# A change to a kernel

A Trainium2 kernel in Tile for eight cores. Each change is traced through the code before it is run; then its result is given, and at the end why.

## The inputs

From the reference program:

~~~python
D_MODEL = 1024
BATCH = 1
SEQ = 256
DEPTH = 1
DEC_BATCH = 1
DEC_SEQ = 1024
PAST_LEN = 128
N_META = 16
GRID_W = 64
HEAD_DIM = 64
ATTN_WIDTH = D_MODEL // 2
N_Q_HEADS = ATTN_WIDTH // HEAD_DIM
N_KV_HEADS = N_Q_HEADS // 4
Q_PER_KV = N_Q_HEADS // N_KV_HEADS
KV_WIDTH = N_KV_HEADS * HEAD_DIM
FOURIER_WIDTH = D_MODEL // 2
N_FOURIER_GROUPS = 4
FOURIER_GROUP = FOURIER_WIDTH // N_FOURIER_GROUPS
D_FF = -(-(8 * D_MODEL) // (3 * 256)) * 256
IN_WIDTH = ATTN_WIDTH + 2 * KV_WIDTH + FOURIER_WIDTH + 2 * D_MODEL
ROPE_AXIS_DIM = HEAD_DIM // 2
ROPE_THETA = 10000.0
Q_BLOCK = 128
EPS = 1e-6
kernel_name = "hybrid_fnet_gqa_axial_rope_encoder"
_drawn_inputs = setup_float32
def setup_float32(seed: int = 0) -> dict:
    key = jax.random.key(0)
    ks = jax.random.split(key, 14)
    def w(k, shape, fan_in, extra=1.0):
        return jax.random.normal(k, shape, jnp.float32) * (fan_in ** -0.5) * extra
    def gain(k, shape):
        return 1.0 + 0.02 * jax.random.normal(k, shape, jnp.float32)
    return {
        "x_prompt": jax.random.normal(ks[0], (BATCH, SEQ, D_MODEL), jnp.float32),
        "x_sample": jax.random.normal(ks[1], (DEC_BATCH, DEC_SEQ, D_MODEL), jnp.float32),
        "meta_tokens": jax.random.normal(ks[2], (N_META, D_MODEL), jnp.float32),
        "norm_mix_g": gain(ks[3], (DEPTH, D_MODEL)),
        "w_in": w(ks[4], (DEPTH, D_MODEL, IN_WIDTH), D_MODEL),
        "q_norm_g": gain(ks[5], (DEPTH, HEAD_DIM)),
        "k_norm_g": gain(ks[6], (DEPTH, HEAD_DIM)),
        "w_attn_o": w(ks[7], (DEPTH, ATTN_WIDTH, D_MODEL), ATTN_WIDTH),
        "w_four_o": w(ks[8], (DEPTH, FOURIER_WIDTH, D_MODEL), FOURIER_WIDTH),
        "w_out": w(ks[9], (DEPTH, D_MODEL, D_MODEL), D_MODEL),
        "norm_ffn_g": gain(ks[10], (DEPTH, D_MODEL)),
        "w_ffn_in": w(ks[11], (DEPTH, D_MODEL, 2 * D_FF), D_MODEL),
        "w_ffn_out": w(ks[12], (DEPTH, D_FF, D_MODEL), D_FF),
        "final_norm_g": gain(ks[13], (D_MODEL,)),
    }
def setup_float32(seed=0):
    import zlib
    import numpy as np
    out = dict(_drawn_inputs(seed))
    spreads = {}
    factors = {'norm_mix_g': 6.827,
     'q_norm_g': 8.0,
     'k_norm_g': 8.0,
     'norm_ffn_g': 4.168,
     'final_norm_g': 2.739}
    for name, (base, spread) in spreads.items():
        noise = np.random.default_rng([zlib.crc32(name.encode()), seed]).standard_normal(out[name].shape)
        drawn = base * np.exp(spread * noise) if base else spread * noise
        out[name] = __import__('jax').numpy.asarray(drawn.astype(out[name].dtype))
    for name, factor in factors.items():
        out[name] = (out[name] * factor).astype(out[name].dtype)
    return out
def setup_inputs():
    return {k: jnp.asarray(v).astype(jnp.bfloat16) for k, v in setup_float32(0).items()}
~~~

## The kernel

This version passes the check below. Parts that the changes do not touch are left out, as marked.

~~~python
import numpy as np
import ml_dtypes
from concourse import mybir
import concourse.bass as bass
from concourse.libnrt import PhysicalAddress, get_dma_mask_from_physical, logical_to_physical_core_id
A8 = ("core_a", "core_b", "hbm")
BF = mybir.dt.bfloat16
F16 = mybir.dt.float16
F32 = mybir.dt.float32
ACT = mybir.ActivationFunctionType
ALU = mybir.AluOpType
AX = mybir.AxisListType
NT = 160
NX = 176
GROUPS = [list(range(8))]
def input_shard_spec():
    return {"x_sample": (None, A8, None), "x_prompt": (None, A8, None), "w_ffn_out": (None, "hbm", None)}
def _consts():
    bf = ml_dtypes.bfloat16
    ident = np.eye(128)
    ones = np.ones((128, 128))
    blk = np.kron(np.eye(2), np.ones((64, 64)))
    cb = np.concatenate([ident, ones, blk], 1).astype(bf)
    d = np.arange(128)
    perm = np.zeros((128, 128))
# ... lines 26 to 31 left out
    rope = np.zeros((8, 128, 2, NX))
# ... lines 33 to 58 left out
def peer(arm, rank):
    lg = arm.logical - arm.logical % 8 + rank
    phys = logical_to_physical_core_id(lg, arm.node_id_4 & 1, trn_type="TRN2")
    pa = PhysicalAddress.from_phys(phys)
    return dict(pid=pa.pnc, routing_id=pa.rid, dma_engine_mask=get_dma_mask_from_physical(arm.pa.phys, phys))
def chunks(n, c):
    return [(i, min(c, n - i)) for i in range(0, n, c)]
def kernel(tc, ins, outs):
# ... lines 67 to 75 left out
    ET = mybir.EngineType
    PE, V, A, G, SP = nc.tensor, nc.vector, nc.scalar, nc.gpsimd, nc.sync
    NA = 96
    NB = 64
    from contextlib import ExitStack
    with ExitStack() as es:
        cp = es.enter_context(tc.tile_pool(name="cp", bufs=1))
        wk = es.enter_context(tc.tile_pool(name="wk", bufs=2))
        pp = es.enter_context(tc.tile_pool(name="pp", bufs=1, space=bass.MemoryType.PSUM))
        wp = es.enter_context(tc.tile_pool(name="wp", bufs=1))
        es.enter_context(tc.manual_schedule(engines={ET.PE, ET.DVE, ET.Activation, ET.Pool, ET.SP}))
        def pA(shape, dt=F32, name="pa", tag="A"):
            return pp.tile(shape, dt, name=name, tag=tag, bufs=2)
        xs = cp.tile([128, 1024], BF, name="xs", tag="xs")
        xp = cp.tile([48, 1024], BF, name="xp", tag="xp")
        cb = cp.tile([128, 3, 128], BF, name="cb")
        cf = cp.tile([128, 5, 128], F16, name="cf")
        gal = cp.tile([32, 128], BF, name="gal")
        V.memset(gal[:], 0.0)
        wz = wk.tile([128, 256], BF, name="wz", bufs=1)
        V.memset(wz[:], 0.0)
        def warm(n):
            pw = pA([128, 256], F32, "pw", "A")
            for _ in range(n):
                PE.matmul(pw[:], lhsT=wz[:, 0:128], rhs=wz[:], start=True, stop=True)
        warm(14)
        SP.dma_start(out=xs[:], in_=ins["x_sample"][0])
        A.dma_start(out=xp[0:32], in_=ins["x_prompt"][0])
        A.dma_start(out=xp[32:48], in_=ins["meta_tokens"][:, :])
        SP.dma_start(out=cb[:], in_=cb_d[:, :].rearrange("p (a b) -> p a b", a=3))
        SP.dma_start(out=cf[:], in_=cf_d[:, :].rearrange("p (a b) -> p a b", a=5))
        for i, nm in enumerate(("norm_mix_g", "norm_ffn_g", "final_norm_g")):
            a = ins[nm][0] if nm != "final_norm_g" else ins[nm]
            G.dma_start(out=gal[8 * i:8 * i + 8], in_=a.rearrange("(k p) -> k p", p=128))
        A.preload_act_table_set("natural_log_exp_and_others")
        ident = cb[:, 0, :]
        ones = cb[:, 1, :]
        blk = cb[:, 2, :]
        perm = cf[:, 0, :]
        identh = cf[:, 3, :]
        swap = cf[:, 4, :]
        w_in = ins["w_in"][0].rearrange("(k p) f -> p k f", p=128)
        w_kv = wp.tile([128, 8, 256], BF, name="w_kv")
        SP.dma_start(out=w_kv[:], in_=w_in[:, :, 512:768])
        for i, nm in enumerate(("q_norm_g", "k_norm_g")):
            SP.dma_start(out=gal[24 + i:25 + i].rearrange("o (h d) -> o h d", h=2), in_=ins[nm][:, :].unsqueeze(1).to_broadcast([1, 2, 64]))
        w_q = wp.tile([128, 8, 512], BF, name="w_q", tag="ring", bufs=7)
        SP.dma_start(out=w_q[:], in_=w_in[:, :, 0:512])
        rope = cp.tile([128, 2, NX], F16, name="rope")
        SP.dma_start(out=rope[:], in_=rope_d[bass.ds(pid, 1)].squeeze(0))
        w_f = wp.tile([128, 8, 512], BF, name="w_f", tag="late2")
        SP.dma_start(out=w_f[:], in_=w_in[:, :, 768:1280])
        eps = cp.tile([128, 1], F32, name="eps")
        V.memset(eps[:], 1e-6)
        mh = cp.tile([128, 2], F32, name="mh")
        V.memset(mh[:], -0.5)
        onef = cp.tile([128, 128], F32, name="onef")
        G.memset(onef[:], 1.0)
        idf = cp.tile([128, 128], F32, name="idf")
        kk = cp.tile([128, 2, NX], F16, name="kk")
        vs = cp.tile([128, 128], BF, name="vs")
        vp = cp.tile([32, 128], BF, name="vp")
        fs = cp.tile([128, 512], BF, name="fs")
        fp = cp.tile([32, 512], BF, name="fp")
        vfm = cp.tile([16, 640], BF, name="vfm")
        kA = cp.tile([128, 8, 2, NT], F16, name="kA", tag="kA")
        vA = cp.tile([128, 8, 128], BF, name="vA")
        vP = cp.tile([32, 8, 128], BF, name="vP")
        fA = cp.tile([128, 8, 512], BF, name="fA", tag="fA")
        fP = cp.tile([32, 8, 512], BF, name="fP", tag="fP")
        vQ = cp.tile([128, 2, 128], BF, name="vQ")
        fQ = cp.tile([128, 2, 512], BF, name="fQ")
        sqd = wk.tile([128, 1024], BF, name="sqd", tag="P")
        sqe = wk.tile([48, 1024], BF, name="sqe", tag="P")
        ssx = cp.tile([128, 2], F32, name="ssx")
        rx = cp.tile([128, 2], F32, name="rx")
        xn = cp.tile([128, 1024], F16, name="xn", tag="xn")
        xpn = cp.tile([48, 1024], F16, name="xpn", tag="xpn")
        V.memset(ssx[:], 1.0)
        A.activation(sqd[:], xs[:], ACT.Square, accum_out=ssx[:, 0:1])
        V.scalar_tensor_tensor(out=sqe[:], in0=xp[:], scalar=1.0, in1=xp[:], op0=ALU.mult, op1=ALU.mult, accum_out=ssx[0:48, 1:2])
        V.tensor_scalar(out=rx[:], in0=ssx[:], scalar1=1.0 / 1024, scalar2=1e-6, op0=ALU.mult, op1=ALU.add)
        G.tensor_tensor(out=rx[:], in0=rx[:], in1=mh[:], op=ALU.pow)
        xT = cp.tile([128, 8, NX], BF, name="xT", tag="xT")
        for hf in range(2):
            ptx = pA([128, 4, 256], BF, "ptx", "S")
            for k in range(4):
                kx = 4 * hf + k
                PE.transpose(ptx[:, k, 0:128], xs[:, kx * 128:(kx + 1) * 128], ident)
                PE.transpose(ptx[:, k, 128:176], xp[:, kx * 128:(kx + 1) * 128], ident[0:48, 0:48])
            A.copy(out=xT[:, 4 * hf:4 * hf + 4], in_=ptx[:, :, 0:NX])
        warm(4)
        g = cp.tile([128, 32], F32, name="g")
        gb = cp.tile([128, 2], F16, name="gb")
        ptg = pA([128, 32], BF, "ptg", "S")
        PE.transpose(ptg[:], gal[:], ident[0:32, 0:32])
        V.tensor_scalar(out=xn[:, 0:512], in0=xs[:, 0:512], scalar1=rx[:, 0:1], scalar2=None, op0=ALU.mult)
        V.tensor_scalar(out=xpn[:, 0:512], in0=xp[:, 0:512], scalar1=rx[0:48, 1:2], scalar2=None, op0=ALU.mult)
        V.tensor_copy(out=g[:], in_=ptg[:])
        V.tensor_scalar(out=xn[:, 512:1024], in0=xs[:, 512:1024], scalar1=rx[:, 0:1], scalar2=None, op0=ALU.mult)
        V.tensor_scalar(out=xpn[:, 512:1024], in0=xp[:, 512:1024], scalar1=rx[0:48, 1:2], scalar2=None, op0=ALU.mult)
        hT = cp.tile([128, 8, NX], F16, name="hT")
        for q in range(4):
            pth = pA([128, 2, 256], F16, "pth", "AT"[q % 2])
            for k in range(2):
                kx = 2 * q + k
                PE.transpose(pth[:, k, 0:128], xn[:, kx * 128:(kx + 1) * 128], identh)
                PE.transpose(pth[:, k, 128:176], xpn[:, kx * 128:(kx + 1) * 128], identh[0:48, 0:48])
            A.activation(hT[:, 2 * q, :], pth[:, 0, 0:NX], ACT.Copy, scale=g[:, 2 * q:2 * q + 1])
            V.tensor_scalar(out=hT[:, 2 * q + 1, :], in0=pth[:, 1, 0:NX], scalar1=g[:, 2 * q + 1:2 * q + 2], scalar2=None, op0=ALU.mult)
        gpm = cp.tile([128, 2], F32, name="gpm")
        V.tensor_copy(out=gb[:], in_=ptg[:, 24:26])
        pgp = pA([128, 2], F32, "pgp", "S")
        qT = cp.tile([128, 4, NT], F16, name="qT")
        ropeg = cp.tile([128, 2, 2, NX], F16, name="ropeg")
        class Rope:
            def __init__(s, src, nb, width, gi, out, tg):
                s.src, s.nb, s.w, s.gi, s.out, s.tg = src, nb, width, gi, out, tg
                t = lambda dt, n: wk.tile([128, nb, width], dt, name=n + "%d" % nb, bufs=1)
                s.sq, s.rs = t(BF, "sqk"), t(F32, "rsk")
                s.qn, s.t1, s.t2 = t(F16, "qn"), t(F32, "t1"), t(F32, "t2")
            def tab(s, i):
                return ropeg[:, s.gi, i, 0:s.w].unsqueeze(1).to_broadcast([128, s.nb, s.w])
            def a_sq(s):
                A.activation(s.sq[:], s.src, ACT.Square)
            def p_sum(s):
                s.ps = pA([128, s.nb, s.w], F32, "psn", s.tg)
                PE.matmul(s.ps[:], lhsT=blk, rhs=s.sq[:], start=True, stop=True)
            def a_rs(s):
                A.activation(s.rs[:], s.ps[:], ACT.Ln, bias=eps[:], scale=1.0 / 64)
                A.activation(s.rs[:], s.rs[:], ACT.Exp, scale=-0.5)
            def v_qn(s):
                V.tensor_tensor(out=s.qn[:], in0=s.src, in1=s.rs[:], op=ALU.mult)
                G.tensor_tensor(out=s.t1[:], in0=s.qn[:], in1=s.tab(0), op=ALU.mult)
            def p_perm(s):
                s.pr = pA([128, s.nb, s.w], F32, "psr", s.tg)
                PE.matmul(s.pr[:], lhsT=perm, rhs=s.qn[:], start=True, stop=True)
            def v_out(s):
                V.tensor_tensor(out=s.t2[:], in0=s.pr[:], in1=s.tab(1), op=ALU.mult)
                V.tensor_tensor(out=s.out, in0=s.t1[:], in1=s.t2[:], op=ALU.add)
        cc_cm = tc.collective(replica_groups=GROUPS, shared_outs=[kA[:], vA[:], vP[:], fA[:], fP[:]], sems=5)
        cc = cc_cm.__enter__()
        w_g = [wp.tile([128, 8, 512], BF, name="w_g%d" % i, tag="ring", bufs=7) for i in range(4)]
        tg = cp.tile([128, 16, NT], BF, name="tg")
        def gates(m0, mn):
            pg = pA([128, 3, NT], F32, "pg", "A")
            for m in range(mn):
                mm = m0 + m
                for k in range(8):
                    PE.matmul(pg[:, m, :], lhsT=w_g[mm // 4][:, k, (mm % 4) * 128:(mm % 4) * 128 + 128], rhs=hT[:, k, 0:NT], start=(k == 0), stop=(k == 7))
            return lambda: A.activation(tg[:, m0:m0 + mn, :], pg[:, 0:mn, :], ACT.Tanh, scale=0.5)
        oT = cp.tile([128, 4, NT], BF, name="oT")
        mm_ = cp.tile([128, 2, 4], F32, name="mm_")
        smS = cp.tile([128, 2, 4, 16], F32, name="smS")
        S, P, PM, PT, st, TT = {}, {}, {}, {}, {}, {}
        def pe_s(p):
            for h in (2 * p, 2 * p + 1):
                S[h] = pA([128, 1024], F32, "S", "S")
            for c in range(2):
                for lo in range(2):
                    PE.matmul(S[2 * p + lo][:, c * 512:c * 512 + 512], lhsT=qT[64 * lo:64 * lo + 64, p, 0:128], rhs=kA[64 * lo:64 * lo + 64, c * 4:c * 4 + 4, (p // 2) ^ lo, 0:128], start=True, stop=True)
        def v_max(h):
            st[h] = wk.tile([128, 8], F32, name="st", bufs=4)
            V.reduce_max(st[h][:, 0:1], S[h][:], axis=AX.X)
            V.tensor_scalar(out=st[h][:, 1:2], in0=st[h][:, 0:1], scalar1=mm_[:, h % 2, h // 2:h // 2 + 1], scalar2=-0.125, op0=ALU.max, op1=ALU.mult)
        def a_exp(h):
            kv, b = h // 4, h % 4
            if b == 0:
                PT[kv] = wk.tile([128, 8, 4, 128], BF, name="PT", bufs=1)
                PM[kv] = wk.tile([128, 4, 16], BF, name="PM")
            P[h] = wk.tile([128, 1024], BF, name="P")
            A.activation(P[h][:], S[h][:], ACT.Exp, bias=st[h][:, 1:2], scale=0.125, accum_out=st[h][:, 2:3])
            A.activation(PM[kv][:, b, :], smS[:, h % 2, h // 2, :], ACT.Exp, bias=st[h][:, 1:2], scale=0.125, accum_out=st[h][:, 3:4])
        def v_norm(h):
            kv, b = h // 4, h % 4
            V.tensor_tensor(out=st[h][:, 4:5], in0=st[h][:, 2:3], in1=st[h][:, 3:4], op=ALU.add)
            V.reciprocal(out=st[h][:, 5:6], in_=st[h][:, 4:5])
            V.tensor_scalar(out=P[h][:], in0=P[h][:], scalar1=st[h][:, 5:6], scalar2=None, op0=ALU.mult)
            G.tensor_scalar(out=PM[kv][:, b, :], in0=PM[kv][:, b, :], scalar1=st[h][:, 5:6], scalar2=None, op0=ALU.mult)
        def pe_t(h):
            TT[h] = pA([128, 8, 128], BF, "TT", "T")
            for c in range(8):
                PE.transpose(TT[h][:, c, :], P[h][:, c * 128:c * 128 + 128], ident)
        def ev_t(h, act):
            kv, b = h // 4, h % 4
            if act:
                A.copy(out=PT[kv][:, 4:8, b, :], in_=TT[h][:, 4:8, :])
            else:
                V.tensor_copy(out=PT[kv][:, 0:4, b, :], in_=TT[h][:, 0:4, :])
        PTm = {}
        def pv_m(kv):
            pm = pA([16, 4, 128], BF, "pm", "T")
            for b in range(4):
                PE.transpose(pm[:, b, :], PM[kv][:, b, :], ident)
            PTm[kv] = wk.tile([16, 4, 128], BF, name="PTm")
            A.copy(out=PTm[kv][:], in_=pm[:])
        def pv_out(kv):
            lo = 64 * kv
            po = pA([128, 2, 128], F32, "po", "A" if kv == 0 else "S")
            for c in range(8):
                for l in range(2):
                    PE.matmul(po[64 * l:64 * l + 64], lhsT=vA[:, c, lo:lo + 64], rhs=PT[kv][:, c].rearrange("p (b l) q -> p l b q", l=2)[:, l], start=(c == 0), stop=False)
            for l in range(2):
                PE.matmul(po[64 * l:64 * l + 64], lhsT=vfm[:, lo:lo + 64], rhs=PTm[kv][:].rearrange("p (b l) q -> p l b q", l=2)[:, l], start=False, stop=True)
            A.copy(out=oT[:, 2 * kv:2 * kv + 2, 0:128], in_=po[:])
        pk = pA([128, 1, NX], F32, "pk", "A")
        for k in range(8):
            PE.matmul(pk[:, 0, :], lhsT=w_kv[:, k, 0:128], rhs=hT[:, k, :], start=(k == 0), stop=(k == 7))
        PE.matmul(pgp[:], lhsT=perm, rhs=gb[:], start=True, stop=True)
        V.tensor_copy(out=gpm[:], in_=pgp[:])
        for i in (1, 0):
            G.tensor_scalar(out=ropeg[:, i, 0, :], in0=rope[:, 0, :], scalar1=g[:, 24 + i:25 + i], scalar2=None, op0=ALU.mult)
            G.tensor_scalar(out=ropeg[:, i, 1, :], in0=rope[:, 1, :], scalar1=gpm[:, i:i + 1], scalar2=None, op0=ALU.mult)
        G.tensor_copy(out=idf[:], in_=ident)
        def q_block(p, b2, b):
            for k in range(8):
                PE.matmul(p[:, b2, :], lhsT=w_q[:, k, 128 * b:128 * b + 128], rhs=hT[:, k, 0:NT], start=(k == 0), stop=(k == 7))
        rk = Rope(pk[:], 1, NX, 1, kk[:, 0:1, :], "T")
        rk.a_sq()
        pv = pA([128, 2, 512], F32, "pv", "S")
        for i, (t0, tn) in enumerate(((0, 128), (128, 48))):
            for k in range(8):
                PE.matmul(pv[0:tn, i, 0:128], lhsT=hT[:, k, t0:t0 + tn], rhs=w_kv[:, k, 128:256], start=(k == 0), stop=(k == 7))
            if i == 0:
                rk.p_sum()
        rk.a_rs()
        rk.v_qn()
        A.copy(out=vs[:], in_=pv[:, 0, 0:128])
        A.copy(out=vp[:], in_=pv[0:32, 1, 0:128])
        A.copy(out=vfm[:, 0:128], in_=pv[32:48, 1, 0:128])
        pq0 = pA([128, 2, NT], F32, "pq", "A")
        q_block(pq0, 0, 0)
        rk.p_perm()
        q_block(pq0, 1, 1)
        rk.v_out()
        psw = pA([128, NX], F32, "psw", "T")
        PE.matmul(psw[:], lhsT=swap, rhs=kk[:, 0, :], start=True, stop=True)
        V.tensor_copy(out=kk[:, 1, :], in_=psw[:])
        RP = "R p f -> S p R f"
        i0 = cc.remote_dma_broadcast_einops(kA[:], kk[:, :, 0:NT], remote_sem=cc.sems[0], repeat="R p a f -> S p R a f")
        i1 = cc.remote_dma_broadcast_einops(vA[:], vs[:], remote_sem=cc.sems[1], repeat=RP)
        i2 = cc.remote_dma_broadcast_einops(vP[:], vp[:], remote_sem=cc.sems[2], repeat=RP)
        for s_, n_, d_ in zip(cc.sems, (i0, i1, i2), (kA, vA, vP)):
            cc.wait_inc(s_, n_, acquire=[d_[:]])
        css = cp.tile([128, 8, 256], F16, name="css", tag="css")
        G.memset(w_g[0][0:1, 0, 0:2], 0.0)
        for i in range(4):
            SP.dma_start(out=w_g[i][:], in_=w_in[:, :, 1280 + 512 * i:1792 + 512 * i])
        SP.dma_start(out=css[:], in_=css_d[bass.ds(pid, 1)].squeeze(0))
        csm = cp.tile([16, 320], F16, name="csm")
        SP.dma_start(out=csm[:], in_=csm_d[bass.ds(pid, 1)].squeeze(0))
        csp = cp.tile([128, 2, 64], F16, name="csp")
        SP.dma_start(out=csp[:], in_=csp_d[bass.ds(pid, 1)].squeeze(0))
        def pe_sm(kv):
            for lo in range(2):
                sm = pA([128, 2, 16], F32, "sm", "T")
                for j in range(2):
                    PE.matmul(sm[:, j, :], lhsT=qT[64 * lo:64 * lo + 64, 2 * kv + j, 0:128], rhs=kk[64 * lo:64 * lo + 64, kv ^ lo, 160:176], start=True, stop=True)
                V.reduce_max(mm_[:, lo, 2 * kv:2 * kv + 2], sm[:], axis=AX.X)
                V.tensor_copy(out=smS[:, lo, 2 * kv:2 * kv + 2], in_=sm[:])
        r0 = Rope(pq0[:], 2, NT, 0, qT[:, 0:2, :], "T")
        r0.a_sq()
        pq1 = pA([128, 2, NT], F32, "pq", "A")
        q_block(pq1, 0, 2)
        r0.p_sum()
        r0.a_rs()
        q_block(pq1, 1, 3)
        r0.v_qn()
        pf0 = pA([128, 512], F32, "pf", "S")
        for k in range(8):
            PE.matmul(pf0[:], lhsT=hT[:, k, 0:128], rhs=w_f[:, k, :], start=(k == 0), stop=(k == 7))
            if k == 1:
                r0.p_perm()
        r0.v_out()
        r1 = Rope(pq1[:], 2, NT, 0, qT[:, 2:4, :], "T")
        r1.a_sq()
        A.copy(out=fs[:], in_=pf0[:])
        r1.p_sum()
        pf1 = pA([128, 256], F32, "pf", "A")
        for k in range(8):
            for l in range(2):
                PE.matmul(pf1[64 * l:64 * l + 48], lhsT=hT[:, k, 128:176], rhs=w_f[:, k, 256 * l:256 * l + 256], start=(k == 0), stop=(k == 7))
        pe_sm(0)
        pe_s(0)
        r1.a_rs()
        v_max(0)
        a_exp(0)
        for l in range(2):
            A.copy(out=fp[:, 256 * l:256 * l + 256], in_=pf1[64 * l:64 * l + 32])
            A.copy(out=vfm[:, 128 + 256 * l:384 + 256 * l], in_=pf1[64 * l + 32:64 * l + 48])
        r1.v_qn()
        r1.p_perm()
        v_max(1)
        r1.v_out()
        i3 = cc.remote_dma_broadcast_einops(fA[:], fs[:], remote_sem=cc.sems[3], repeat=RP)
        i4 = cc.remote_dma_broadcast_einops(fP[:], fp[:], remote_sem=cc.sems[4], repeat=RP)
        w_aof = wp.tile([128, 2, 4, 1024], BF, name="w_aof", tag="late1")
# ... lines 373 to 375 left out
        for s_, n_, d_ in zip(cc.sems[3:], (i3, i4), (fA, fP)):
            cc.wait_inc(s_, n_, acquire=[d_[:]])
        cc_cm.__exit__(None, None, None)
        qP = cp.tile([128, 4, 32], F16, name="qP")
        for kv in range(2):
            for lo in range(2):
                A.dma_start(out=qP[64 * kv:64 * kv + 64].rearrange("p (bb l) q -> p bb l q", l=2)[:, :, lo, :], in_=qT[64 * lo:64 * lo + 64, 2 * kv:2 * kv + 2, 128:160])
        for a in range(4):
            SP.dma_start(out=vQ[32 * a:32 * a + 32, :, :], in_=vP[:].rearrange("p (b a) f -> p b a f", a=4)[:, :, a, :])
        SP.dma_start(out=w_aof[:, 0], in_=ins["w_attn_o"][0].rearrange("(k p) f -> p k f", p=128))
        SP.dma_start(out=w_aof[:, 1], in_=ins["w_four_o"][0].rearrange("(k p) f -> p k f", p=128))
        for a in range(4):
            SP.dma_start(out=fQ[32 * a:32 * a + 32, :, :], in_=fP[:].rearrange("p (b a) f -> p b a f", a=4)[:, :, a, :])
        w_o = wp.tile([128, 8, 1024], BF, name="w_o", tag="late2")
        SP.dma_start(out=w_o[:], in_=ins["w_out"][0].rearrange("(k p) f -> p k f", p=128))
        yT = cp.tile([128, 4, NT], BF, name="yT")
        def fourier_a(j):
            fc = slice(128 * j, 128 * j + 128)
            pf = pA([128, 320], F32, "pfo", "A")
            for c in range(8):
                PE.matmul(pf[:, 0:256], lhsT=fA[:, c, fc], rhs=css[:, c, :], start=(c == 0), stop=False)
            PE.matmul(pf[:, 0:256], lhsT=vfm[:, 128 + 128 * j:256 + 128 * j], rhs=csm[:, 0:256], start=False, stop=True)
            for c in range(2):
                PE.matmul(pf[:, 256:320], lhsT=fQ[:, c, fc], rhs=csp[:, c, :], start=(c == 0), stop=False)
            PE.matmul(pf[:, 256:320], lhsT=vfm[:, 128 + 128 * j:256 + 128 * j], rhs=csm[:, 256:320], start=False, stop=True)
            ab = wk.tile([128, 320], BF, name="ab")
            V.tensor_copy(out=ab[:], in_=pf[:])
            return ab
        def fourier_b(j, ab):
            py = pA([128, NT], F32, "py", "T")
            PE.matmul(py[:, 0:128], lhsT=cf[:, 1, :], rhs=ab[:, 0:128], start=True, stop=False)
            PE.matmul(py[:, 0:128], lhsT=cf[:, 2, :], rhs=ab[:, 128:256], start=False, stop=True)
            PE.matmul(py[:, 128:160], lhsT=cf[:, 1, :], rhs=ab[:, 256:288], start=True, stop=False)
            PE.matmul(py[:, 128:160], lhsT=cf[:, 2, :], rhs=ab[:, 288:320], start=False, stop=True)
            V.tensor_copy(out=yT[:, j, :], in_=py[:])
        class Prompt:
            def __init__(s, kv):
                s.kv, s.lo = kv, 64 * kv
            def s1(s):
                lo = s.lo
                s.S = pA([128, 272], F32, "Sp", "S")
                lq = qP[lo:lo + 64].rearrange("p b q -> p (b q)")
                PE.matmul(s.S[:, 0:256], lhsT=lq, rhs=kA[lo:lo + 64, :, 0, 128:160], start=True, stop=True)
                PE.matmul(s.S[:, 256:272], lhsT=lq, rhs=kk[lo:lo + 64, 0, 160:176], start=True, stop=True)
                s.st = wk.tile([128, 8], F32, name="st", bufs=4)
                V.reduce_max(s.st[:, 0:1], s.S[:], axis=AX.X)
                V.tensor_scalar(out=s.st[:, 1:2], in0=s.st[:, 0:1], scalar1=-0.125, scalar2=None, op0=ALU.mult)
                s.P = wk.tile([128, 272], BF, name="Pp")
                A.activation(s.P[:], s.S[:], ACT.Exp, bias=s.st[:, 1:2], scale=0.125, accum_out=s.st[:, 2:3])
            def s2(s):
                V.reciprocal(out=s.st[:, 3:4], in_=s.st[:, 2:3])
                V.tensor_scalar(out=s.P[:], in0=s.P[:], scalar1=s.st[:, 3:4], scalar2=None, op0=ALU.mult)
                T = pA([128, 3, 128], BF, "Tp", "T")
                PE.transpose(T[:, 0, :], s.P[:, 0:128], ident)
                PE.transpose(T[:, 1, :], s.P[:, 128:256], ident)
                PE.transpose(T[0:16, 2, :], s.P[:, 256:272], ident)
                s.PT = wk.tile([128, 3, 128], BF, name="PTp")
                A.copy(out=s.PT[:, 0:2], in_=T[:, 0:2])
                A.copy(out=s.PT[0:16, 2], in_=T[0:16, 2])
            def s3(s):
                lo = s.lo
                po = pA([128, 2, 32], F32, "pop", "S")
                for c in range(3):
                    for l in range(2):
                        if c < 2:
                            PE.matmul(po[64 * l:64 * l + 64], lhsT=vQ[:, c, lo:lo + 64], rhs=s.PT[:, c, :].rearrange("p (b l q) -> p l b q", l=2, b=2)[:, l], start=(c == 0), stop=False)
                        else:
                            PE.matmul(po[64 * l:64 * l + 64], lhsT=vfm[:, lo:lo + 64], rhs=s.PT[0:16, 2, :].rearrange("p (b l q) -> p l b q", l=2, b=2)[:, l], start=False, stop=True)
                A.copy(out=oT[:, 2 * s.kv:2 * s.kv + 2, 128:160], in_=po[:])
        pr0, pr1 = Prompt(0), Prompt(1)
        for p in range(4):
            a, b = 2 * p, 2 * p + 1
            if p:
                v_max(a)
                ev_t(a - 1, True)
                a_exp(a)
                v_max(b)
                ev_t(a - 1, False)
            if p == 2:
                pv_m(0)
                pv_out(0)
            ta = gates(4 * p, 2)
            v_norm(a)
            a_exp(b)
            pe_t(a)
            if p == 0:
                pe_sm(1)
            ta()
            ta = gates(4 * p + 2, 2)
            if p < 3:
                pe_s(p + 1)
            v_norm(b)
            ta()
            ev_t(a, True)
            ev_t(a, False)
            if p == 3:
                pr0.s1()
                ab0 = fourier_a(0)
            pe_t(b)
        ev_t(7, True)
        ev_t(7, False)
        pr1.s1()
        ab1 = fourier_a(1)
        pr0.s2()
        pv_m(1)
        fourier_b(0, ab0)
        ab2 = fourier_a(2)
        pr1.s2()
        pv_out(1)
        fourier_b(1, ab1)
        pr0.s3()
        ab3 = fourier_a(3)
        pr1.s3()
        fourier_b(2, ab2)
        mg = cp.tile([128, 8, NT], BF, name="mg", tag="mg")
        for i, (m0, mn) in enumerate(chunks(8, 3)):
# ... lines 492 to 497 left out
            if i == 0:
                fourier_b(3, ab3)
            for m in range(mn):
                cs = slice((m0 + m) * 128, (m0 + m) * 128 + 128)
                for k in range(4):
                    PE.matmul(pb_[:, m, :], lhsT=w_fo[:, k, cs], rhs=yT[:, k, :], start=(k == 0), stop=(k == 3))
            t1 = wk.tile([128, 3, NT], BF, name="g1")
            t2 = wk.tile([128, 3, NT], BF, name="g2")
# ... lines 506 to 510 left out
        CH = chunks(11, 2)
        wfi = []
        for j, (m0, mn) in enumerate(CH):
            t = wp.tile([128, 2, 8, 256], BF, name="wfi", tag="ring", bufs=7)
# ... lines 515 to 519 left out
        for j in range(4):
            t = wp.tile([128, 11, 256], BF, name="wf2", tag="ring", bufs=7)
            SP.dma_start(out=t[:], in_=w_f2[:, :, 256 * j:256 * j + 256])
            wf2.append(t)
        x2 = cp.tile([128, 8, NT], F32, name="x2")
        xg2 = cp.tile([128, 8, NT], BF, name="xg2", tag="css")
        sq2 = cp.tile([128, 8, NT], BF, name="sq2", tag="xn")
        px = [pA([128, 3, NT], F32, "px", t) for t in "TSS"]
        CX = chunks(8, 3)
# ... lines 529 to 537 left out
        xr = cp.tile([128, 8, NT], BF, name="xr")
        rr2 = cp.tile([128, 2, NT], F32, name="rr2")
        rt2 = cp.tile([128, 2], F32, name="rt2")
        dg = cp.tile([128, NT], F32, name="dg", tag="dg")
        rcv = {}
        pball = cp.tile([128, 1280], BF, name="pball", tag="kA")
        pb = {}
        for ph, n in ((0, NA), (1, NB)):
            for hf in range(2):
                rcv[ph, hf] = cp.tile([128, 4, n], BF, name="rcv%d%d" % (ph, hf))
                o_ = ph * 768 + hf * 4 * n
                pb[ph, hf] = pball[:, o_:o_ + 4 * n].rearrange("p (m t) -> p m t", m=4)
        acts = cp.tile([128, 11, 2, NT], BF, name="acts", tag="fA")
        def to_partner(cc, dst, src, sem):
            for arm in tc.SwitchCoreId([ET.Pool], n=256):
                p = peer(arm, (arm.logical % 8) ^ 1)
                n = bin(p["dma_engine_mask"]).count("1")
                cc.remote_dma(dst, src, remote_sem=sem, **p)
            cc.wait_inc(sem, n, acquire=[dst])
        def ffn_in(own, j):
# ... lines 558 to 565 left out
            def evac():
                sg = wk.tile([128, 2, NT], BF, name="sg")
                rb = rr2[:, 1 - own, :].unsqueeze(1).to_broadcast([128, mn, NT])
                gn = wk.tile([128, 2, NT], F32, name="gn")
                un = wk.tile([128, 2, NT], BF, name="un")
                V.tensor_tensor(out=gn[:, 0:mn], in0=pg[:, 0:mn], in1=rb, op=ALU.mult)
                A.activation(sg[:, 0:mn], gn[:, 0:mn], ACT.Silu)
                V.tensor_tensor(out=un[:, 0:mn], in0=pu[:, 0:mn], in1=rb, op=ALU.mult)
                V.tensor_tensor(out=acts[:, m0:m0 + mn, 1 - own, :], in0=sg[:, 0:mn], in1=un[:, 0:mn], op=ALU.mult)
            return evac
        CT = ((0, 128), (128, 32))
# ... lines 577 to 596 left out
        sq3 = cp.tile([128, 8, NT], BF, name="sq3", tag="xn")
        xg3 = cp.tile([128, 8, NT], BF, name="xg3", tag="mg")
        x3 = cp.tile([128, 8, NT], F32, name="x3", tag="fP")
        os_ = {0: cp.tile([NA, 1024], BF, name="osa", tag="xs"), 1: cp.tile([NB, 1024], BF, name="osb", tag="xp")}
        oA = wp.tile([NA, 8, 1024], BF, name="oA", tag="late1")
        oB = wp.tile([NB, 8, 1024], BF, name="oB", tag="late2")
        TS = ((0, NA), (NA, NB))
        so = outs[1][0].rearrange("(r p) f -> p r f", p=128)
        with tc.collective(replica_groups=GROUPS, shared_outs=[r_[:] for r_ in rcv.values()] + [oA[:], oB[:]], sems=6, alternate_barrier_sems=True) as cc:
            def to_first(dst, src, sem):
                for arm in tc.SwitchCoreId([ET.Pool], n=256):
                    r = arm.logical % 8
                    cc.remote_dma(dst[:, r, :], src, remote_sem=sem, **peer(arm, 0))
                    if r == 0:
                        n = 0
                        for q in range(8):
                            lg = arm.logical - arm.logical % 8 + q
                            ph = logical_to_physical_core_id(lg, arm.node_id_4 & 1, trn_type="TRN2")
                            n += bin(get_dma_mask_from_physical(ph, arm.pa.phys)).count("1")
                        cc.wait_inc(sem, n, acquire=[dst[:]])
            def out_mm(ph, m0, mn, tag):
                t0, tn = TS[ph]
                hf = m0 // 4
                py = pA([128, mn, 2, tn], F32, "pyo", tag)
                for m in range(mn):
                    mm = m0 + m
                    for k in range(11):
                        PE.matmul(py[:, m], lhsT=wf2[mm // 2][:, k, 128 * (mm % 2):128 * (mm % 2) + 128], rhs=acts[:, k, :, t0:t0 + tn], start=(k == 0), stop=(k == 10))
                def evac():
                    A.copy(out=pb[ph, hf][:, m0 - 4 * hf:m0 - 4 * hf + mn, :], in_=py[:, :, 1, :])
                    V.tensor_tensor(out=x2[:, m0:m0 + mn, t0:t0 + tn], in0=py[:, :, 0, :], in1=x2[:, m0:m0 + mn, t0:t0 + tn], op=ALU.add)
                return evac
            def send(ph, hf):
                to_partner(cc, rcv[ph, hf][:], pb[ph, hf], cc.sems[2 * ph + hf])
            def x3_of(ph, hf):
                t0, tn = TS[ph]
                sl = (slice(None), slice(4 * hf, 4 * hf + 4), slice(t0, t0 + tn))
                xi = V.tensor_tensor(out=x3[sl], in0=x2[sl], in1=rcv[ph, hf][:], op=ALU.add)
                A.activation(sq3[sl], x3[sl], ACT.Square)
                V.tensor_tensor(out=xg3[sl], in0=x3[sl], in1=g[:, 16 + 4 * hf:20 + 4 * hf].unsqueeze(2).to_broadcast([128, 4, tn]), op=ALU.mult)
                return xi
            pss, ptt, uu = {}, {}, {}
            def sum_mm(ph, hf):
                t0, tn = TS[ph]
                if hf == 0:
                    pss[ph] = pA([128, 1], F32, "sst", "T")
                    ptt[ph] = pA([128, 8, 128], BF, "pt", "T")
                    uu[ph] = wk.tile([128, 2], F32, name="ut")
                for k in range(4 * hf, 4 * hf + 4):
                    PE.matmul(pss[ph][0:tn], lhsT=sq3[:, k, t0:t0 + tn], rhs=ones[:, 0:1], start=(k == 0), stop=(k == 7))
                for k in range(4 * hf, 4 * hf + 4):
                    PE.transpose(ptt[ph][0:tn, k, :], xg3[:, k, t0:t0 + tn], ident)
            def finish(ph):
                t0, tn = TS[ph]
                u = uu[ph]
                V.tensor_scalar(out=u[0:tn, 0:1], in0=pss[ph][0:tn], scalar1=1.0 / 1024, scalar2=1e-6, op0=ALU.mult, op1=ALU.add)
                G.tensor_tensor(out=u[0:tn, 1:2], in0=u[0:tn, 0:1], in1=mh[0:tn, 0:1], op=ALU.pow)
                ptf = ptt[ph][0:tn].rearrange("p a b -> p (a b)")
                V.tensor_scalar(out=os_[ph][:, 0:576], in0=ptf[:, 0:576], scalar1=u[0:tn, 1:2], scalar2=None, op0=ALU.mult)
                A.activation(os_[ph][:, 576:1024], ptf[:, 576:1024], ACT.Copy, scale=u[0:tn, 1:2])
# ... lines 657 to 684 left out
            with tc.If(pid == 0):
                st2 = SP.dma_start(out=so[0:NA, 4:8], in_=oA[:, 4:8])
                tc.add_manual_dep(st2.ins, xi.ins.name, mybir.DependencyInfo(mybir.DependencyClass.Sync, mybir.DependencyReason.DATA), reason="behind the exchange")
# ... lines 688 to 694 left out
~~~

## The check

Each version is built for the chip and then run in the instruction-level simulator with its race detector on. The run must end, and the outputs must be finite and agree with the reference within bounds. A version can fail by a data race, a semaphore race, a deadlock, NaN or inf, wrong values, a read of memory that it has not written, or a refusal by the build. The simulator fills memory that was never written with NaN and refuses most reads of bytes that still belong to an earlier tile. Tile gives a tile its slot at its first write; tiles of one tag take their slots in the order in which the code first writes them, while other ready work may be reordered; a deadlock over slots is found when the kernel is built.

## Change 1, to the kernel above

~~~diff
--- before.py
+++ after.py
@@ -98,10 +98,10 @@
             pw = pA([128, 256], F32, "pw", "A")
             for _ in range(n):
                 PE.matmul(pw[:], lhsT=wz[:, 0:128], rhs=wz[:], start=True, stop=True)
-        warm(14)
+        warm(26)
         SP.dma_start(out=xs[:], in_=ins["x_sample"][0])
         A.dma_start(out=xp[0:32], in_=ins["x_prompt"][0])
-        A.dma_start(out=xp[32:48], in_=ins["meta_tokens"][:, :])
+        SP.dma_start(out=xp[32:48], in_=ins["meta_tokens"][:, :])
         SP.dma_start(out=cb[:], in_=cb_d[:, :].rearrange("p (a b) -> p a b", a=3))
         SP.dma_start(out=cf[:], in_=cf_d[:, :].rearrange("p (a b) -> p a b", a=5))
         for i, nm in enumerate(("norm_mix_g", "norm_ffn_g", "final_norm_g")):
@@ -157,23 +157,24 @@
         V.tensor_scalar(out=rx[:], in0=ssx[:], scalar1=1.0 / 1024, scalar2=1e-6, op0=ALU.mult, op1=ALU.add)
         G.tensor_tensor(out=rx[:], in0=rx[:], in1=mh[:], op=ALU.pow)
         xT = cp.tile([128, 8, NX], BF, name="xT", tag="xT")
-        for hf in range(2):
-            ptx = pA([128, 4, 256], BF, "ptx", "S")
+        g = cp.tile([128, 32], F32, name="g")
+        gb = cp.tile([128, 2], F16, name="gb")
+        def raw_t(hf):
+            ptx = pA([128, 4, 256], BF, "ptx", "T")
             for k in range(4):
                 kx = 4 * hf + k
                 PE.transpose(ptx[:, k, 0:128], xs[:, kx * 128:(kx + 1) * 128], ident)
                 PE.transpose(ptx[:, k, 128:176], xp[:, kx * 128:(kx + 1) * 128], ident[0:48, 0:48])
             A.copy(out=xT[:, 4 * hf:4 * hf + 4], in_=ptx[:, :, 0:NX])
-        warm(4)
-        g = cp.tile([128, 32], F32, name="g")
-        gb = cp.tile([128, 2], F16, name="gb")
         ptg = pA([128, 32], BF, "ptg", "S")
         PE.transpose(ptg[:], gal[:], ident[0:32, 0:32])
         V.tensor_scalar(out=xn[:, 0:512], in0=xs[:, 0:512], scalar1=rx[:, 0:1], scalar2=None, op0=ALU.mult)
         V.tensor_scalar(out=xpn[:, 0:512], in0=xp[:, 0:512], scalar1=rx[0:48, 1:2], scalar2=None, op0=ALU.mult)
         V.tensor_copy(out=g[:], in_=ptg[:])
+        V.tensor_copy(out=gb[:], in_=ptg[:, 24:26])
         V.tensor_scalar(out=xn[:, 512:1024], in0=xs[:, 512:1024], scalar1=rx[:, 0:1], scalar2=None, op0=ALU.mult)
         V.tensor_scalar(out=xpn[:, 512:1024], in0=xp[:, 512:1024], scalar1=rx[0:48, 1:2], scalar2=None, op0=ALU.mult)
+        pgp = pA([128, 2], F32, "pgp", "S")
         hT = cp.tile([128, 8, NX], F16, name="hT")
         for q in range(4):
             pth = pA([128, 2, 256], F16, "pth", "AT"[q % 2])
@@ -181,11 +182,13 @@
                 kx = 2 * q + k
                 PE.transpose(pth[:, k, 0:128], xn[:, kx * 128:(kx + 1) * 128], identh)
                 PE.transpose(pth[:, k, 128:176], xpn[:, kx * 128:(kx + 1) * 128], identh[0:48, 0:48])
+            if q == 0:
+                PE.matmul(pgp[:], lhsT=perm, rhs=gb[:], start=True, stop=True)
             A.activation(hT[:, 2 * q, :], pth[:, 0, 0:NX], ACT.Copy, scale=g[:, 2 * q:2 * q + 1])
             V.tensor_scalar(out=hT[:, 2 * q + 1, :], in0=pth[:, 1, 0:NX], scalar1=g[:, 2 * q + 1:2 * q + 2], scalar2=None, op0=ALU.mult)
-        gpm = cp.tile([128, 2], F32, name="gpm")
-        V.tensor_copy(out=gb[:], in_=ptg[:, 24:26])
-        pgp = pA([128, 2], F32, "pgp", "S")
+            if q == 0:
+                gpm = cp.tile([128, 2], F32, name="gpm")
+                V.tensor_copy(out=gpm[:], in_=pgp[:])
         qT = cp.tile([128, 4, NT], F16, name="qT")
         ropeg = cp.tile([128, 2, 2, NX], F16, name="ropeg")
         class Rope:
@@ -216,6 +219,7 @@
         cc_cm = tc.collective(replica_groups=GROUPS, shared_outs=[kA[:], vA[:], vP[:], fA[:], fP[:]], sems=5)
         cc = cc_cm.__enter__()
         w_g = [wp.tile([128, 8, 512], BF, name="w_g%d" % i, tag="ring", bufs=7) for i in range(4)]
+        SP.dma_start(out=w_g[0][:, :, 0:256], in_=w_in[:, :, 1280:1536])
         tg = cp.tile([128, 16, NT], BF, name="tg")
         def gates(m0, mn):
             pg = pA([128, 3, NT], F32, "pg", "A")
@@ -228,15 +232,15 @@
         mm_ = cp.tile([128, 2, 4], F32, name="mm_")
         smS = cp.tile([128, 2, 4, 16], F32, name="smS")
         S, P, PM, PT, st, TT = {}, {}, {}, {}, {}, {}
-        def pe_s(p):
-            for h in (2 * p, 2 * p + 1):
-                S[h] = pA([128, 1024], F32, "S", "S")
+        def pe_s(h):
+            lo, p = h % 2, h // 2
+            S[h] = pA([128, 1024], F32, "S", "S")
             for c in range(2):
-                for lo in range(2):
-                    PE.matmul(S[2 * p + lo][:, c * 512:c * 512 + 512], lhsT=qT[64 * lo:64 * lo + 64, p, 0:128], rhs=kA[64 * lo:64 * lo + 64, c * 4:c * 4 + 4, (p // 2) ^ lo, 0:128], start=True, stop=True)
+                PE.matmul(S[h][:, c * 512:c * 512 + 512], lhsT=qT[64 * lo:64 * lo + 64, p, 0:128], rhs=kA[64 * lo:64 * lo + 64, c * 4:c * 4 + 4, (p // 2) ^ lo, 0:128], start=True, stop=True)
         def v_max(h):
             st[h] = wk.tile([128, 8], F32, name="st", bufs=4)
             V.reduce_max(st[h][:, 0:1], S[h][:], axis=AX.X)
+        def v_nm(h):
             V.tensor_scalar(out=st[h][:, 1:2], in0=st[h][:, 0:1], scalar1=mm_[:, h % 2, h // 2:h // 2 + 1], scalar2=-0.125, op0=ALU.max, op1=ALU.mult)
         def a_exp(h):
             kv, b = h // 4, h % 4
@@ -246,11 +250,14 @@
             P[h] = wk.tile([128, 1024], BF, name="P")
             A.activation(P[h][:], S[h][:], ACT.Exp, bias=st[h][:, 1:2], scale=0.125, accum_out=st[h][:, 2:3])
             A.activation(PM[kv][:, b, :], smS[:, h % 2, h // 2, :], ACT.Exp, bias=st[h][:, 1:2], scale=0.125, accum_out=st[h][:, 3:4])
+        def v_rc(h):
+            V.tensor_tensor(out=st[h][:, 4:5], in0=st[h][:, 2:3], in1=st[h][:, 3:4], op=ALU.add)
+        def v_rr(h):
+            V.reciprocal(out=st[h][:, 5:6], in_=st[h][:, 4:5])
         def v_norm(h):
             kv, b = h // 4, h % 4
-            V.tensor_tensor(out=st[h][:, 4:5], in0=st[h][:, 2:3], in1=st[h][:, 3:4], op=ALU.add)
-            V.reciprocal(out=st[h][:, 5:6], in_=st[h][:, 4:5])
-            V.tensor_scalar(out=P[h][:], in0=P[h][:], scalar1=st[h][:, 5:6], scalar2=None, op0=ALU.mult)
+            V.tensor_scalar(out=P[h][:, 0:640], in0=P[h][:, 0:640], scalar1=st[h][:, 5:6], scalar2=None, op0=ALU.mult)
+            G.tensor_scalar(out=P[h][:, 640:1024], in0=P[h][:, 640:1024], scalar1=st[h][:, 5:6], scalar2=None, op0=ALU.mult)
             G.tensor_scalar(out=PM[kv][:, b, :], in0=PM[kv][:, b, :], scalar1=st[h][:, 5:6], scalar2=None, op0=ALU.mult)
         def pe_t(h):
             TT[h] = pA([128, 8, 128], BF, "TT", "T")
@@ -278,17 +285,15 @@
             for l in range(2):
                 PE.matmul(po[64 * l:64 * l + 64], lhsT=vfm[:, lo:lo + 64], rhs=PTm[kv][:].rearrange("p (b l) q -> p l b q", l=2)[:, l], start=False, stop=True)
             A.copy(out=oT[:, 2 * kv:2 * kv + 2, 0:128], in_=po[:])
+        for i in (1, 0):
+            G.tensor_scalar(out=ropeg[:, i, 0, :], in0=rope[:, 0, :], scalar1=g[:, 24 + i:25 + i], scalar2=None, op0=ALU.mult)
+            G.tensor_scalar(out=ropeg[:, i, 1, :], in0=rope[:, 1, :], scalar1=gpm[:, i:i + 1], scalar2=None, op0=ALU.mult)
         pk = pA([128, 1, NX], F32, "pk", "A")
         for k in range(8):
             PE.matmul(pk[:, 0, :], lhsT=w_kv[:, k, 0:128], rhs=hT[:, k, :], start=(k == 0), stop=(k == 7))
-        PE.matmul(pgp[:], lhsT=perm, rhs=gb[:], start=True, stop=True)
-        V.tensor_copy(out=gpm[:], in_=pgp[:])
-        for i in (1, 0):
-            G.tensor_scalar(out=ropeg[:, i, 0, :], in0=rope[:, 0, :], scalar1=g[:, 24 + i:25 + i], scalar2=None, op0=ALU.mult)
-            G.tensor_scalar(out=ropeg[:, i, 1, :], in0=rope[:, 1, :], scalar1=gpm[:, i:i + 1], scalar2=None, op0=ALU.mult)
         G.tensor_copy(out=idf[:], in_=ident)
-        def q_block(p, b2, b):
-            for k in range(8):
+        def q_block(p, b2, b, ka=0, kb=8):
+            for k in range(ka, kb):
                 PE.matmul(p[:, b2, :], lhsT=w_q[:, k, 128 * b:128 * b + 128], rhs=hT[:, k, 0:NT], start=(k == 0), stop=(k == 7))
         rk = Rope(pk[:], 1, NX, 1, kk[:, 0:1, :], "T")
         rk.a_sq()
@@ -304,10 +309,11 @@
         A.copy(out=vp[:], in_=pv[0:32, 1, 0:128])
         A.copy(out=vfm[:, 0:128], in_=pv[32:48, 1, 0:128])
         pq0 = pA([128, 2, NT], F32, "pq", "A")
-        q_block(pq0, 0, 0)
+        q_block(pq0, 0, 0, 0, 4)
         rk.p_perm()
+        q_block(pq0, 0, 0, 4, 8)
+        rk.v_out()
         q_block(pq0, 1, 1)
-        rk.v_out()
         psw = pA([128, NX], F32, "psw", "T")
         PE.matmul(psw[:], lhsT=swap, rhs=kk[:, 0, :], start=True, stop=True)
         V.tensor_copy(out=kk[:, 1, :], in_=psw[:])
@@ -318,8 +324,9 @@
         for s_, n_, d_ in zip(cc.sems, (i0, i1, i2), (kA, vA, vP)):
             cc.wait_inc(s_, n_, acquire=[d_[:]])
         css = cp.tile([128, 8, 256], F16, name="css", tag="css")
-        G.memset(w_g[0][0:1, 0, 0:2], 0.0)
-        for i in range(4):
+        G.memset(w_g[0][0:1, 0, 256:258], 0.0)
+        SP.dma_start(out=w_g[0][:, :, 256:512], in_=w_in[:, :, 1536:1792])
+        for i in range(1, 4):
             SP.dma_start(out=w_g[i][:], in_=w_in[:, :, 1280 + 512 * i:1792 + 512 * i])
         SP.dma_start(out=css[:], in_=css_d[bass.ds(pid, 1)].squeeze(0))
         csm = cp.tile([16, 320], F16, name="csm")
@@ -351,22 +358,24 @@
         r1.a_sq()
         A.copy(out=fs[:], in_=pf0[:])
         r1.p_sum()
+        pe_sm(0)
+        pe_s(0)
         pf1 = pA([128, 256], F32, "pf", "A")
         for k in range(8):
             for l in range(2):
                 PE.matmul(pf1[64 * l:64 * l + 48], lhsT=hT[:, k, 128:176], rhs=w_f[:, k, 256 * l:256 * l + 256], start=(k == 0), stop=(k == 7))
-        pe_sm(0)
-        pe_s(0)
+        pe_s(1)
         r1.a_rs()
         v_max(0)
+        v_nm(0)
         a_exp(0)
         for l in range(2):
             A.copy(out=fp[:, 256 * l:256 * l + 256], in_=pf1[64 * l:64 * l + 32])
             A.copy(out=vfm[:, 128 + 256 * l:384 + 256 * l], in_=pf1[64 * l + 32:64 * l + 48])
+        raw_t(0)
         r1.v_qn()
         r1.p_perm()
-        v_max(1)
-        r1.v_out()
+        raw_t(1)
         i3 = cc.remote_dma_broadcast_einops(fA[:], fs[:], remote_sem=cc.sems[3], repeat=RP)
         i4 = cc.remote_dma_broadcast_einops(fP[:], fp[:], remote_sem=cc.sems[4], repeat=RP)
         w_aof = wp.tile([128, 2, 4, 1024], BF, name="w_aof", tag="late1")
@@ -376,10 +385,6 @@
         for s_, n_, d_ in zip(cc.sems[3:], (i3, i4), (fA, fP)):
             cc.wait_inc(s_, n_, acquire=[d_[:]])
         cc_cm.__exit__(None, None, None)
-        qP = cp.tile([128, 4, 32], F16, name="qP")
-        for kv in range(2):
-            for lo in range(2):
-                A.dma_start(out=qP[64 * kv:64 * kv + 64].rearrange("p (bb l) q -> p bb l q", l=2)[:, :, lo, :], in_=qT[64 * lo:64 * lo + 64, 2 * kv:2 * kv + 2, 128:160])
         for a in range(4):
             SP.dma_start(out=vQ[32 * a:32 * a + 32, :, :], in_=vP[:].rearrange("p (b a) f -> p b a f", a=4)[:, :, a, :])
         SP.dma_start(out=w_aof[:, 0], in_=ins["w_attn_o"][0].rearrange("(k p) f -> p k f", p=128))
@@ -413,7 +418,7 @@
                 s.kv, s.lo = kv, 64 * kv
             def s1(s):
                 lo = s.lo
-                s.S = pA([128, 272], F32, "Sp", "S")
+                s.S = pA([128, 272], F32, "Sp", "A")
                 lq = qP[lo:lo + 64].rearrange("p b q -> p (b q)")
                 PE.matmul(s.S[:, 0:256], lhsT=lq, rhs=kA[lo:lo + 64, :, 0, 128:160], start=True, stop=True)
                 PE.matmul(s.S[:, 256:272], lhsT=lq, rhs=kk[lo:lo + 64, 0, 160:176], start=True, stop=True)
@@ -425,7 +430,7 @@
             def s2(s):
                 V.reciprocal(out=s.st[:, 3:4], in_=s.st[:, 2:3])
                 V.tensor_scalar(out=s.P[:], in0=s.P[:], scalar1=s.st[:, 3:4], scalar2=None, op0=ALU.mult)
-                T = pA([128, 3, 128], BF, "Tp", "T")
+                T = pA([128, 3, 128], BF, "Tp", "A")
                 PE.transpose(T[:, 0, :], s.P[:, 0:128], ident)
                 PE.transpose(T[:, 1, :], s.P[:, 128:256], ident)
                 PE.transpose(T[0:16, 2, :], s.P[:, 256:272], ident)
@@ -434,7 +439,7 @@
                 A.copy(out=s.PT[0:16, 2], in_=T[0:16, 2])
             def s3(s):
                 lo = s.lo
-                po = pA([128, 2, 32], F32, "pop", "S")
+                po = pA([128, 2, 32], F32, "pop", "A")
                 for c in range(3):
                     for l in range(2):
                         if c < 2:
@@ -443,49 +448,56 @@
                             PE.matmul(po[64 * l:64 * l + 64], lhsT=vfm[:, lo:lo + 64], rhs=s.PT[0:16, 2, :].rearrange("p (b l q) -> p l b q", l=2, b=2)[:, l], start=False, stop=True)
                 A.copy(out=oT[:, 2 * s.kv:2 * s.kv + 2, 128:160], in_=po[:])
         pr0, pr1 = Prompt(0), Prompt(1)
-        for p in range(4):
-            a, b = 2 * p, 2 * p + 1
-            if p:
-                v_max(a)
-                ev_t(a - 1, True)
-                a_exp(a)
-                v_max(b)
-                ev_t(a - 1, False)
-            if p == 2:
+        for i in range(8):
+            if i < 7:
+                v_max(i + 1)
+            ta = gates(2 * i, 1)
+            v_rc(i)
+            if i < 7:
+                v_nm(i + 1)
+                a_exp(i + 1)
+            v_rr(i)
+            if i:
+                ev_t(i - 1, False)
+            v_norm(i)
+            if i == 0:
+                r1.v_out()
+            if i < 6:
+                pe_s(i + 2)
+            tb = gates(2 * i + 1, 1)
+            ta()
+            if i:
+                ev_t(i - 1, True)
+            if i == 1:
+                pe_sm(1)
+                qP = cp.tile([128, 4, 32], F16, name="qP")
+                for kv in range(2):
+                    for lo in range(2):
+                        A.dma_start(out=qP[64 * kv:64 * kv + 64].rearrange("p (bb l) q -> p bb l q", l=2)[:, :, lo, :], in_=qT[64 * lo:64 * lo + 64, 2 * kv:2 * kv + 2, 128:160])
+            if i == 4:
                 pv_m(0)
                 pv_out(0)
-            ta = gates(4 * p, 2)
-            v_norm(a)
-            a_exp(b)
-            pe_t(a)
-            if p == 0:
-                pe_sm(1)
-            ta()
-            ta = gates(4 * p + 2, 2)
-            if p < 3:
-                pe_s(p + 1)
-            v_norm(b)
-            ta()
-            ev_t(a, True)
-            ev_t(a, False)
-            if p == 3:
                 pr0.s1()
+            if i == 5:
+                pr0.s2()
+                pr1.s1()
+            if i == 6:
+                pr0.s3()
+                pr1.s2()
+            if i == 7:
+                pr1.s3()
                 ab0 = fourier_a(0)
-            pe_t(b)
+            pe_t(i)
+            tb()
+        pv_m(1)
+        ab1 = fourier_a(1)
         ev_t(7, True)
         ev_t(7, False)
-        pr1.s1()
-        ab1 = fourier_a(1)
-        pr0.s2()
-        pv_m(1)
         fourier_b(0, ab0)
         ab2 = fourier_a(2)
-        pr1.s2()
+        fourier_b(1, ab1)
         pv_out(1)
-        fourier_b(1, ab1)
-        pr0.s3()
         ab3 = fourier_a(3)
-        pr1.s3()
         fourier_b(2, ab2)
         mg = cp.tile([128, 8, NT], BF, name="mg", tag="mg")
         for i, (m0, mn) in enumerate(chunks(8, 3)):
~~~

### Trace

1. Hunks in order.
 - `warm(26)`: more matmuls into one `pw` tile (tag A). The meta rows of `xp` move to the SP queue.
 - `raw_t(hf)`: the `ptx` transposes become a function on tag T, called later. `g`, `gb`, `pgp` and `gpm` move earlier, and `warm(4)` goes.
 - `w_g[0]` is loaded in two halves, with the memset at columns 256:258.
 - `pe_s` is per head; `v_max` splits off `v_nm`; `v_norm` splits off `v_rc` and `v_rr`; GpSimd scales `P[h][:, 640:1024]`.
 - The `ropeg` ops move up; `q_block` takes a k range; `rk.v_out` moves.
 - `pe_sm(0)` and `pe_s(0)` go before `pf1`; `r1.v_out` and `qP` go into the loop.
 - `Sp`, `Tp` and `pop` go from S or T to A. The attention loop runs over 8 heads, and the tail is reordered.

2. Early part. `gb` is copied from `ptg[:, 24:26]` directly after `g`, so `ptg` has its reads before `pv` needs an S slot. `PE.matmul(pgp[:], lhsT=perm, rhs=gb[:]` waits on that VectorE copy, which waits on the `ptg` transpose, earlier on PE. `gpm` is written at q = 0 and first read by the moved `ropeg` ops. Those read only SBUF (`rope`, `g`, `gpm`), as the Trainium skill's PSUM page requires of GpSimd. Names and producers agree.

3. `w_g[0]`: source columns 1280:1536 fill 0:256, and 1536:1792 fill 256:512; together they are the old 1280:1792. The memset bytes lie inside the second DMA's range and outside the first's, so Pool orders only the second half. Ring use is `w_q` plus four, of seven slots.

4. `q_block(pq0, 0, 0, 0, 4)` then `(4, 8)`: start at k = 0, stop at k = 7, with `p_perm` between them in a T bank. Group 1 of `pq0` starts after group 0 has ended, so its clearing of the written bits cannot spoil an open sum. `rk.v_out` still follows `p_perm` and precedes `psw`.

5. Tag T before the loop: `psn` of r1, sm, sm, ptx, `psr` of r1, ptx, then TT0. Does the second `sm` block on r1's `psn`? Its reader is `r1.a_rs`, on ScalarE behind only `r1.a_sq` and the `fs` copy, both fed by earlier PE work. The second `ptx` can use the first one's slot after its `A.copy`, which stands behind `a_exp(0)`; that needs S0 and `mm_`, both fed by earlier PE work. `psr` stays live until `r1.v_out` at i = 0, whose `t1` comes from GpSimd ahead of i3 and i4. Every wait points back.

6. Tag S: ptg, pgp, pv, pf0, S0, S1, and S2 at i = 0. S2 needs `v_max(0)` and `a_exp(0)`, both before the loop. S3 at i = 1 needs head 1's, issued at i = 0. S7 at i = 5 needs head 5's, issued at i = 4. Heads 4 to 7 read `qT[:, 2:4]`; `pe_s(4)` is at i = 2 and `r1.v_out` at i = 0. `a_exp(4)` at i = 3 reads `smS` from `pe_sm(1)` at i = 1. Nothing is read before its write.

7. Split normalisation: VectorE scales columns 0:640 and GpSimd 640:1024, disjoint, and `pe_t(h)` reads both. P has two slots: `a_exp(i + 1)` waits for `pe_t(i - 1)`, which ends trip i - 1 on PE. `st` with four slots runs st3, st4, st5, pr0, st6, pr1, st7; even in rotation st7 would replace st5, finished at i = 5. `PT[1]` is first written by `ev_t(4, ...)` at i = 5, after `pv_out(0)` at i = 4. These reuses are ordered.

8. Tag A at i = 4 is the hard place. PE issues `gates(8,1)`, `gates(9,1)`, `po`, `Sp`. ScalarE issues `a_exp(5)`, `ta()`, `ev_t(3, True)`, the `PTm` copy, the `oT` copy, the Exp of `Sp`, and only then `tb()`. With slots in strict rotation, `Sp` would need the slot of gates 9, freed by `tb()`, which stands behind the Exp of `Sp`: a cycle. Are slots given in rotation?

9. Tile allocates from a free pool, so `Sp` may take the slot that `po` left. The starting kernel tests this. At p = 0 it issues `pe_t(0)` and then two `sm` tiles on T. By rotation the second `sm` would need TT0's slot, freed by `ev_t(0, True)`. That stands on ScalarE behind the Tanh of `gates(2, 2)`, which PE issues after the `sm`. Rotation would deadlock a version that passes; the second `sm` must have reused the first's slot. So `Sp` waits on `A.copy(out=oT...)`, ahead of its own Exp, and the cycle does not form.

10. Later trips with one A slot held until `tb()`:
 - i = 5: `Tp` takes what `ta()` freed, and `Sp` of pr1 follows the two `s.PT` copies.
 - i = 6: `pop`, then `Tp` after pr0's `oT` copy.
 - i = 7: `pop`, then `pfo` after pr1's `oT` copy; the `ab` copy is on VectorE.

 At each trip the freeing instruction precedes `tb()` on ScalarE.

11. T in the loop: at i = 1 both `sm` tiles follow `ev_t(0, False)` and `ev_t(0, True)`, and TT1 follows the `sm` reads. At i = 4 `pm` follows TT2's release, and TT4 follows `ev_t(3)`. In the tail, `pm` follows TT6's release, and `py` follows either the `PTm` copy or `ev_t(7)`. `ab` has two slots: ab2 waits on `fourier_b(0)` and ab3 on `fourier_b(1)`, each issued before it on PE.

12. `qP` is written at i = 1 by DMAs that wait on `r1.v_out`, and first read by `pr0.s1` at i = 4. The closure finds the name because the loop assigns it in the enclosing function. Cross-core: the kA, vA, vP, fA and fP sends use data made before the loop, so no core's send depends on loop work behind its receive. Both Pool halves of `v_norm` merely come later.

13. PSUM sharing: each S tile now takes one row group (64*lo), and the other head writes another tile. That suits the Trainium skill's warning on different row tiles in one bank. `ptx` is 2048 bytes, exactly one bank, and `Sp` 1088; no tag grows.

14. No fault was found. The riskiest new access is the `Sp` write at i = 4 while gates 9 waits for `tb()`; the free pool and the `oT` copy ahead of the Exp close it. The forecast is a pass, with a slot deadlock as the remaining doubt.

Verdict before the run: it passes the check (chance of passing: 87 in 100).

### Result

The version passed the check.

## Why change 1 passed

A near version read memory that it had not written, or went out of bounds:

~~~text
concourse.bass_interp.WorkerFailure: Worker process crashed during simulation: 1 (exit code 1), 2 (exit code 1), 3 (exit code 1), 4 (exit code 1), 5 (exit code 1), 6 (exit code 1), 7 (exit code 1), 8 (exit code 1)
Worker 1 raised RuntimeError: Attempt to read data for sbuf tensor qT_239 (id: 44) accessed memory that's uninitialized
(The other workers' errors are in this exception's `raised`, and on stderr.)
~~~

From that version to this one:

~~~diff
--- before.py
+++ after.py
@@ -386,8 +386,4 @@
             cc.wait_inc(s_, n_, acquire=[d_[:]])
         cc_cm.__exit__(None, None, None)
-        qP = cp.tile([128, 4, 32], F16, name="qP")
-        for kv in range(2):
-            for lo in range(2):
-                A.dma_start(out=qP[64 * kv:64 * kv + 64].rearrange("p (bb l) q -> p bb l q", l=2)[:, :, lo, :], in_=qT[64 * lo:64 * lo + 64, 2 * kv:2 * kv + 2, 128:160])
         for a in range(4):
             SP.dma_start(out=vQ[32 * a:32 * a + 32, :, :], in_=vP[:].rearrange("p (b a) f -> p b a f", a=4)[:, :, a, :])
@@ -475,4 +471,8 @@
             if i == 1:
                 pe_sm(1)
+                qP = cp.tile([128, 4, 32], F16, name="qP")
+                for kv in range(2):
+                    for lo in range(2):
+                        A.dma_start(out=qP[64 * kv:64 * kv + 64].rearrange("p (bb l) q -> p bb l q", l=2)[:, :, lo, :], in_=qT[64 * lo:64 * lo + 64, 2 * kv:2 * kv + 2, 128:160])
             if i == 4:
                 pv_m(0)
~~~

The easiest place to break is the gather of `qP`. Change 1 moves `r1.v_out()` into the loop, at `if i == 0`, and that call is the only writer of `qT[:, 2:4, :]`. The `qP` DMAs read `qT[64 * lo:64 * lo + 64, 2 * kv:2 * kv + 2, 128:160]`, so the two with `kv = 1` read exactly those blocks. In this version they stand at `if i == 1`, one trip after the write, and the first use, `pr0.s1()`, is at `i == 4`.

The near version kept the four DMAs straight after `cc_cm.__exit__`, before the loop. Its only printed difference is that position. Its message names `qT_239` as uninitialized but not the reader; it is one of the `kv = 1` DMAs, since the place of the four DMAs is all that differs from the passing version and the `kv = 0` ones read what `r0.v_out()` had already written.

The deciding rule is Tile's, and the message fits it: Tile derives a wait from accesses already traced, so a read written ahead of its only writer gets none and meets unwritten bytes. Other readers of blocks 2 and 3 also come after the write: `pe_sm(1)` at `i == 1` and `pe_s(4)` to `pe_s(7)` from `i == 2` on. The PSUM moves to tag A hold too, as the run built and ended.

On a chip. No chip run of this version is shown, and a pass in the simulator leaves that open.

The trace in hindsight. The forecast was right. Step 12 decided it: `qP` is "written at i = 1 by DMAs that wait on r1.v_out"; step 6 closes the same question for `pe_s(4)`. Step 14 ranked the tag A slot for `Sp` as riskiest, while the near failure was at `qT`.

Step 13 is false in "each S tile now takes one row group": the earlier `pe_s` already wrote `S[2 * p + lo]` only from `qT[64 * lo:64 * lo + 64, p, 0:128]`, so nothing changed there.

Steps 9 and 10 rest on inferred free-pool slot choice, supported by the starting kernel's two `sm` tiles after `pe_t(0)`. The passing build settles the doubt of a slot deadlock for this version.

To carry over. When a producer call such as `r1.v_out()` is moved later in the code, find every reader of the blocks it writes, DMAs included, and check that each still stands after it in code order.
